# A change to a kernel

A Trainium2 kernel in raw Bass. Each change is traced through the code before it is run; then its result is given, and at the end why.

## The inputs

From the reference program:

~~~python
D_MODEL = 1024
BATCH = 1
SEQ = 1024
DEPTH = 1
DEC_BATCH = 8
DEC_SEQ = 4
PAST_LEN = 4096
PAGE_SIZE = 128
N_HEADS = 8
QK_NOPE = 64
QK_ROPE = 32
V_DIM = 64
Q_LORA = 384
KV_LORA = 256
CONV_DIM = 512
CONV_WIDTH = 31
D_FF = 2816
N_MEM = 256
MEM_HEADS = 4
MEM_HEAD_DIM = D_MODEL // MEM_HEADS
ROPE_BASE = 10000.0
EPS = 1e-6
QUERY_BLOCK = 128
NEG_INF = -1e30
ATTN_SCALE = (QK_NOPE + QK_ROPE) ** -0.5
MEM_SCALE = MEM_HEAD_DIM ** -0.5
D_IN = Q_LORA + KV_LORA + QK_ROPE + 2 * CONV_DIM
D_MIX = N_HEADS * V_DIM + CONV_DIM
kernel_name = 'hymba_mla_conformer_macaron_decoder_step'
~~~

The reference program's inputs, by name, type and shape:

~~~text
x_prompt: float32 [1, 1024, 1024]
x_sample: float32 [8, 4, 1024]
mem_prompt: float32 [1, 256, 1024]
cache_kv_latent: float32 [1, 320, 128, 256]
cache_k_rope: float32 [1, 320, 128, 32]
state_conv: float32 [1, 8, 30, 512]
cache_mem_k: float32 [1, 8, 256, 4, 256]
cache_mem_v: float32 [1, 8, 256, 4, 256]
page_table: int32 [8, 32]
ffn1_norm: float32 [1, 1024]
ffn1_w_gate: float32 [1, 1024, 2816]
ffn1_w_up: float32 [1, 1024, 2816]
ffn1_w_down: float32 [1, 2816, 1024]
mix_norm: float32 [1, 1024]
w_in: float32 [1, 1024, 1696]
q_norm: float32 [1, 384]
w_q_up: float32 [1, 384, 768]
kv_norm: float32 [1, 256]
w_k_up: float32 [1, 256, 8, 64]
w_v_up: float32 [1, 256, 8, 64]
conv_w: float32 [1, 31, 512]
conv_b: float32 [1, 512]
conv_ln_g: float32 [1, 512]
conv_ln_b: float32 [1, 512]
w_out: float32 [1, 1024, 1024]
cross_norm: float32 [1, 1024]
mem_norm: float32 [1, 1024]
w_cq: float32 [1, 1024, 1024]
w_mk: float32 [1, 1024, 1024]
w_mv: float32 [1, 1024, 1024]
w_co: float32 [1, 1024, 1024]
ffn2_norm: float32 [1, 1024]
ffn2_w_gate: float32 [1, 1024, 2816]
ffn2_w_up: float32 [1, 1024, 2816]
ffn2_w_down: float32 [1, 2816, 1024]
final_norm: float32 [1024]
~~~

## The kernel

This version passes the check below. Parts that the changes do not touch are left out, as marked.

~~~python
from contextlib import ExitStack
import numpy as np
import concourse.bass as bass
from concourse import mybir
F32 = mybir.dt.float32
F32R = mybir.dt.float32r
I32 = mybir.dt.int32
ALU = mybir.AluOpType
ACT = mybir.ActivationFunctionType
AX_X = mybir.AxisListType.X
P = 128
D_MODEL = 1024
# ... lines 13 to 40 left out
QT = SEQ // P
# ... lines 42 to 44 left out
KH = KC // 2
# ... lines 46 to 126 left out
def hybrid_layer(nc, a, o):
    ctx = ExitStack()
    with ctx:
# ... lines 130 to 176 left out
        def late_tiles(tag, squares, factors, sums, roots):
            return dict(sq=at("sq" + tag, [P, NTT, TT], squares), rs=at("rs" + tag, [P, NTT, TT], factors),
# ... lines 179 to 186 left out
        for n, name in enumerate(("A22", "A11", "S3", "A21", "A12", "S1", "S2")):
# ... lines 188 to 243 left out
        pt_t = [at("pt_t%d" % n, [P, SEQ], off) for n, off in enumerate((-(-k_end // 32) * 32 + 12 * SEQ, -(-k_end // 32) * 32 + 16 * SEQ, raw_off, raw_off + 4096))]
# ... lines 245 to 251 left out
        c_nat = [at("c_nat%d" % n, [P, ROW_KEYS, KV_LORA], off) for n, off in enumerate(c_off)]
# ... lines 253 to 304 left out
        ring = [at("ring%d" % n, [P, D_MODEL], off) for n, off in
                enumerate((raw_off + 4096, x_end, const_off + 4 * C_COS, const_off + 4 * C_COS + 4096, raw_off, lo_off, lo_off + 4096))]
# ... lines 307 to 319 left out
        xt_done, xt_act, xt_dve = sem("xt_done_setup_ps_and_y_pe"), sem("xt_and_y_act"), sem("xt_and_y_dve")
# ... lines 321 to 369 left out
        y_pe, y_act, y_dve = (xt_done, 2 * (QT + 1) + 2), (xt_act, 0), (xt_dve, 2 * (QT + 1))
# ... lines 371 to 381 left out
        for i, (t, hs) in enumerate(SETS):
# ... lines 383 to 400 left out
        FIRST_HEADS = [i for i, (rope, _, tt) in enumerate(QG) if not rope and tt == 0][-1] + 1
# ... lines 402 to 457 left out
        class Norm:
            s_sq, s_ms, s_rt, s_rs, s_xn, s_hi, s_lo = (
                sem("norm_" + s) for s in ("squares", "sums", "roots", "recips", "scaled", "hi", "lo"))
            def __init__(self, n, width, g0, tiles, nt, src, hi, lo, by_plane, second):
                self.second = second
                self.n, self.width, self.g0, self.tiles, self.nt = n, width, g0, tiles, nt
                self.src, self.hi, self.lo = src, hi, lo
                self.of, self.ot, self.oh = norm_ends
                norm_ends[0] += n * len(tiles)
                norm_ends[1] += len(tiles)
                self.lows_here = n * len(tiles) - (len(tiles) if second else 0)
                norm_ends[2] += n * len(tiles)
                self.split_order = ([(tt, k) for k in range(n) for tt in range(NTT)] if by_plane else
                                    [(tt, k) for tt in range(NTT) for k in range(n)])
            def scaled_all(self):
                return self.s_xn, self.of + self.n * len(self.tiles)
            def split_planes(self, k):
                return self.s_lo, self.oh + max(i for i, (_, kk) in enumerate(self.split_order) if kk <= k) + 1
            def split_all(self):
                return self.s_lo, self.oh + self.lows_here
            def squares(self, act, tt):
                c0, w = self.tiles[tt]
                for k in range(self.n):
                    i = self.of + tt * self.n + k
                    sq = tt * self.n + k
                    if sq >= 3 or self.second:
                        act.wait_ge(self.s_ms, max(i - 2, self.of))
                    act.activation(self.nt["sq"][:, sq % 3, 0:w], self.src(k, c0, w), ACT.Square).then_inc(self.s_sq, 1)
            def root(self, act, tt):
# ... lines 487 to 489 left out
                w = self.tiles[tt][1]
                act.activation(self.nt["rt"][:, tt % 2, 0:w], ps[:, 6 + tt % 2, 0:w], ACT.Sqrt,
                               bias=epsc[:, 0:1], scale=1.0 / self.width).then_inc(self.s_rt, 1)
            def highs(self, act):
                for tt, k in self.split_order:
                    c0, w = self.tiles[tt]
                    act.wait_ge(self.s_xn, self.of + tt * self.n + k + 1)
                    act.activation(self.hi(k, c0, w), self.src(k, c0, w), ACT.Copy).then_inc(self.s_hi, 1)
            def sum(self, pe, tt):
                w = self.tiles[tt][1]
# ... lines 500 to 506 left out
            def lows(self, pool):
                for i, (tt, k) in enumerate(self.split_order[:self.lows_here]):
                    c0, w = self.tiles[tt]
# ... lines 510 to 512 left out
            def last_lows(self, dve, done):
                for i, (tt, k) in list(enumerate(self.split_order))[self.lows_here:]:
                    c0, w = self.tiles[tt]
# ... lines 516 to 518 left out
            def recip(self, dve, tt):
                w = self.tiles[tt][1]
# ... lines 521 to 524 left out
            def scaled(self, dve, tt):
                c0, w = self.tiles[tt]
# ... lines 527 to 616 left out
        EARLY_TOK = (NTT - 1) * TT // P
        class Halves(LateNorm):
            EDGES = [("S1", j) for j in range(KH)]
            SUM_HIGHS = [(name, j) for name in ("S1", "S2", "S3", "S4") for j in range(KH)]
            COPIES = [(name, j) for name in ("S1", "S3") for j in range(KH)]
            SUMS = [(name, j) for j in range(KH) for name in ("S1", "S2")] + [(name, j) for name in ("S3", "S4") for j in range(KH)]
            POOL_LOWS = [(name, j) for name in ("S1", "S3", "S4") for j in range(KH)]
# ... lines 624 to 627 left out
            def __init__(self, nth, g0, nt, parts):
                LateNorm.__init__(self, g0, nt, None, None, split=False)
                self.nth, self.oh = nth, norm_ends[2]
                self.highs, self.dve_lows = parts + self.SUM_HIGHS, parts + [("S2", j) for j in range(KH)]
# ... lines 632 to 638 left out
            def high_known(self, name, j):
                return self.s_hi, self.oh + self.highs.index((name, j)) + 1
            def copy_known(self, name, j):
                return self.s_copied, self.nth * len(self.COPIES) + self.COPIES.index((name, j)) + 1
            def sum_known(self, name, j):
                return self.s_summed, self.nth * len(self.SUMS) + self.SUMS.index((name, j)) + 1
            def low_known(self, name, j):
                if (name, j) in self.POOL_LOWS:
                    return self.s_pool_low, self.nth * len(self.POOL_LOWS) + self.POOL_LOWS.index((name, j)) + 1
                return self.s_lo, self.oh + self.dve_lows.index((name, j)) + 1
# ... lines 649 to 654 left out
            def copies(self, act, name, of):
                for j in range(KH):
                    act.activation(op_v[name][:, j, :], self.x_part(of, j), ACT.Copy, scale=self.gain(of, j)).then_inc(self.s_copied, 1)
            def sum_highs(self, act, name):
                for j in range(KH):
                    act.wait_ge(*self.sum_known(name, j))
                    act.activation(op_hi[name][:, j, :], op_v[name][:, j, :], ACT.Copy).then_inc(self.s_hi, 1)
            def summed_with(self, dve, name, of, held, op, j):
                dve.scalar_tensor_tensor(out=op_v[name][:, j, :], in0=self.x_part(of, j), scalar=self.gain(of, j),
                                         in1=op_v[held][:, j, :], op0=ALU.mult, op1=op).then_inc(self.s_summed, 1)
            def first_sums(self, dve):
                for j in range(KH):
                    dve.wait_ge(*self.copy_known("S1", j))
                    self.summed_with(dve, "S1", "A21", "S1", ALU.add, j)
                    dve.wait_ge(*self.sum_known("S1", j))
                    self.summed_with(dve, "S2", "A11", "S1", ALU.subtract, j)
            def second_sums(self, dve):
                for j in range(KH):
                    dve.wait_ge(*self.copy_known("S3", j))
                    self.summed_with(dve, "S3", "A11", "S3", ALU.subtract, j)
            def last_sum(self, dve, j):
                dve.wait_ge(*self.sum_known("S2", j))
                self.summed_with(dve, "S4", "A12", "S2", ALU.add, j)
            def sum_low(self, eng, name, j, done):
                eng.wait_ge(*self.high_known(name, j))
                eng.tensor_tensor(op_lo[name][:, j, :], op_v[name][:, j, :], op_hi[name][:, j, :].bitcast(F32),
                                  ALU.subtract).then_inc(done, 1)
            def second_low(self, dve, j):
                dve.wait_ge(*self.sum_known("S4", j))
                self.sum_low(dve, "S2", j, self.s_lo)
                if j == KH - 1:
                    dve.nop().then_inc(self.s_lo, len(self.highs) - len(self.dve_lows))
            def pool_lows(self, pool, name):
                for j in range(KH):
                    self.sum_low(pool, name, j, self.s_pool_low)
            def quarter_factors(self, q):
                return self.s_rs, self.ot + (1, 2, 3, 3)[q]
        class FirstHalves(Halves):
            def __init__(self, nth, g0, nt):
                Halves.__init__(self, nth, g0, nt, [(q, k) for q in range(4) for k in range(KC)])
            def part(self, q, k):
                name, c0 = self.QUARTER[q][k // KH]
                return name, slice(c0, c0 + QW)
            def high(self, act, q, k):
                name, cols = self.part(q, k)
                act.activation(op_hi[name][:, k % KH, cols], x_res[:, k, q * QW:(q + 1) * QW], ACT.Copy,
                               scale=gains[:, self.g0 + k:self.g0 + k + 1]).then_inc(self.s_hi, 1)
            def low(self, dve, q, k):
                name, cols = self.part(q, k)
                dve.wait_ge(*self.high_known(q, k))
                dve.scalar_tensor_tensor(out=op_lo[name][:, k % KH, cols], in0=x_res[:, k, q * QW:(q + 1) * QW],
                                         scalar=gains[:, self.g0 + k:self.g0 + k + 1],
                                         in1=op_hi[name][:, k % KH, cols].bitcast(F32), op0=ALU.mult,
                                         op1=ALU.subtract).then_inc(self.s_lo, 1)
            def plane_waits(self, pe, q, k):
                pe.wait_ge(*self.low_known(q, k))
            def squares(self, act, i):
                w = TOK[i][1]
                act.activation(x_in[0:w, i, :], x_in[0:w, i, :], ACT.Square,
                               accum_out=x_stats[0:w, 0, i:i + 1]).then_inc(self.s_sq, 2 if i < QT else KC)
# ... lines 715 to 722 left out
            def spread(self, pe, tt):
# ... lines 724 to 726 left out
                for i, (c0, w) in enumerate(TOK):
# ... lines 728 to 738 left out
            def bank_free(self, pe, q):
                if q >= 2:
                    pe.wait_ge(self.s_rs, (3, 2)[q - 2])
        class SecondHalves(Halves):
            ORDER = [0, 4, 1, 5, 2, 6, 3, 7]
            LAST = KH - 1
            def __init__(self, nth, g0, nt):
                Halves.__init__(self, nth, g0, nt, [(name, j) for j in range(KH - 1) for name in ("A11", "A21", "A12")] +
# ... lines 747 to 749 left out
            def squares(self, act, n, added, value):
                for tt in range(NTT):
                    act.wait_ge(added, value + NTT * n + tt + 1)
                    x = x_res[:, self.ORDER[n], tt * TT:(tt + 1) * TT]
                    if n == 0:
                        act.activation(self.nt["acc"][:, tt, :], x, ACT.Square).then_inc(self.s_acc, 1)
                    else:
                        act.wait_ge(self.s_acc, self.of + NTT * (n - 1) + tt + 1)
                        act.activation(self.nt["sq"][:, tt, :], x, ACT.Square).then_inc(self.s_sq, 1)
                if n == 0:
                    act.nop().then_inc(self.s_sq, NTT)
# ... lines 761 to 768 left out
            def act(self, act, added, value):
                for j in range(KH):
                    if j == self.LAST:
                        self.highs_ahead(act)
                    self.squares(act, 2 * j, added, value)
                    self.part_high(act, "A11", j)
                    self.part_high(act, "A21", j)
                    if j == self.LAST:
                        act.wait_ge(added, value + NTT * KC)
                        self.part_high(act, "A12", j)
                        self.part_high(act, "A22", j)
                        self.squares(act, 2 * j + 1, added, value)
                    else:
                        self.squares(act, 2 * j + 1, added, value)
                        self.part_high(act, "A12", j)
# ... lines 784 to 811 left out
            def bank_free(self, pe, q):
                if q >= 2:
                    pe.wait_ge(self.s_rt, self.ot + (3, 2)[q - 2])
        class SevenFFN:
# ... lines 816 to 822 left out
            OPERAND = ["A11", "A12", "S3", "S2", "S1", "A22", "S4"]
# ... lines 824 to 843 left out
            (products, evicted, acted, summed, down_done, added) = (
                sem("seven_" + x) for x in ("products", "evicted", "acted", "weight_sums", "down", "added"))
# ... lines 846 to 848 left out
            def __init__(self, nth, u0, norm, nxt, wg, wu, wd):
                self.nth, self.norm, self.nxt, self.u0 = nth, norm, nxt, u0 - FF_LEAD
                self.landed0 = 0 if nth == 0 else FF_LOADS + (u0 - U_WIN) // 2
# ... lines 852 to 854 left out
            def plain_event(self, c, name):
                return self.evicted, self.nth * self.TOTAL_EV + c * len(self.PLAIN_EVENTS) + self.PLAIN_EVENTS.index(name) + 1
            def plain_act(self, c, name):
                return self.acted, self.nth * self.TOTAL_ACT + c * len(self.PLAIN_ACTS) + self.PLAIN_ACTS.index(name) + 1
            def plain_product(self, c, u, q):
                return self.products, self.nth * self.TOTAL_MM + 16 * c + 4 * u + q + 1
# ... lines 861 to 870 left out
            def event(self, g, c, name):
                return self.evicted, self.nth * self.TOTAL_EV + self.EV0 + self.N_EV * (2 * g + c) + self.EVENTS.index(name) + 1
            def act_done(self, g, c, name):
                return self.acted, self.nth * self.TOTAL_ACT + self.ACT0 + self.N_ACT * (2 * g + c) + self.ACTS.index(name) + 1
            def product_done(self, g, c, unit, s):
                return self.products, self.nth * self.TOTAL_MM + self.MM0 + self.N_MM * (2 * g + c) + 2 * unit + s + 1
# ... lines 877 to 880 left out
            def sum_done(self, g, c, unit):
                return self.summed, 8 * (self.GROUPS - 1) * self.nth + 8 * (g - 1) + 4 * c + self.SUM_AT[unit]
            def down_unit(self, view, g, n):
                return past(view, self.UNITS * g + 15 + n)
            def tile_added(self, g, i):
                return self.added, self.N_TILES * (self.GROUPS * self.nth + g) + i + 1
            def tile_done(self, g, i):
                return self.down_done, self.N_TILES * (self.GROUPS * self.nth + g) + i + 1
# ... lines 889 to 928 left out
            def plain_products(self, pe, c, u, q, free=None, planes=range(KH), starts_unit=False):
# ... lines 930 to 933 left out
                for k in planes:
                    if c == 0:
                        self.norm.plane_waits(pe, q, KH * (u % 2) + k)
# ... lines 937 to 944 left out
                if planes[-1] == KH - 1:
                    mm.then_inc(self.products, 1)
            def unit_known(self, pe, c, u):
                pe.wait_ge(*self.plain_unit(self.low, c, u))
            def pe(self, pe, opening, closing=None):
                def first_waits(unit, s, k):
                    if s == 0 and self.OPERAND[unit][0] == "S":
                        pe.wait_ge(*self.norm.low_known(self.OPERAND[unit], k))
                def chunk(g, c, first):
# ... lines 954 to 967 left out
                    for unit in range(7):
# ... lines 969 to 971 left out
                        for s in range(2):
# ... lines 973 to 985 left out
                            mm.then_inc(self.products, 1)
                def down(g, last, plain=False):
                    tiles, banks = self.tiles_of(last, plain)
                    in_order = tiles[0] == (0, 0)
                    opened, freed_by = set(), {2: "silu_second0", 3: "silu_second1", 0: "up_first0", 1: "up_first1",
                                               4: "low_first0", 5: "low_first1", 6: "low_second0", 7: "low_second1"}
                    def bank_free(bank):
                        if plain and bank in self.PLAIN_GATE:
                            return self.plain_act(1, "silu%d" % self.PLAIN_GATE.index(bank))
                        if plain:
                            return self.plain_event(1, "low%d" % self.PLAIN_UP.index(bank))
                        return self.act_done(g, 1, freed_by[bank]) if bank in (2, 3) else self.event(g, 1, freed_by[bank])
                    def plane(i, c):
                        mb, tt = tiles[i]
# ... lines 1000 to 1002 left out
                        if c == 0:
# ... lines 1004 to 1006 left out
                            else:
                                pe.wait_ge(*bank_free(banks[i]))
# ... lines 1009 to 1028 left out
                    for i in range(4, self.N_TILES):
                        plane(i, 0)
                        plane(i, 1)
                        if last and closing and i >= self.N_TILES - 6:
                            closing(i - self.N_TILES + 6)
                def plain():
                    opening()
# ... lines 1036 to 1048 left out
            def tiles_of(self, last, plain):
                if last and self.nth:
                    return self.LAST_TILES, self.LAST_BANKS
                return (self.PLAIN_TILES if last or plain else self.TILES), self.TILE_BANKS
            def weight_high(self, act, g, c, unit, waits):
                for known, value in waits:
                    act.wait_ge(known, value)
                h = self.home(c, unit)
                src = home_v[h] if unit in self.SUM_AT else self.raw(unit)
                act.activation(home_hi[h][:, :], src[:, :], ACT.Copy).then_inc(self.high[0], 1)
            def direct_high(self, act, g, c, unit):
                n = 7 * c + unit
                self.weight_high(act, g, c, unit, [self.raw_landed(1 if unit == self.UP2 else 0, g, c),
                                                   past(self.used, self.UNITS * g + n - 4)])
            def plain_high(self, act, c, u, *free):
                act.wait_ge(*self.raw_landed(u // 2, 0, c))
                for known, value in free:
                    act.wait_ge(known, value)
                n = 4 * c + u
                if n >= HOMES:
                    act.wait_ge(*past(self.used, FF_LEAD + n - 4))
                act.activation(home_hi[self.plain_home(c, u)][:, :], self.plain_raw(u), ACT.Copy).then_inc(self.high[0], 1)
            def sum_high(self, act, g, c, unit):
                self.weight_high(act, g, c, unit, [self.sum_done(g, c, unit)])
            def down_high(self, act, g, n):
                act.wait_ge(*self.raw_landed(n // 2, g, 2))
                self.home_free(act, g, 14 + n)
# ... lines 1076 to 1082 stand in the diff
                        out = f_silu[:, q, :] if q < 2 else f_part[q - 2][:, :]
                        act.activation(out, ps[:, self.PLAIN_GATE[q], 0:QW], ACT.Silu).then_inc(self.acted, 1)
                def plain_highs(c):
                    for q in range(4):
                        act.wait_ge(*self.plain_event(c, "gated%d" % q))
                        act.activation(f_ghi[:, c, q * QW:(q + 1) * QW], ps[:, self.PLAIN_UP[q], 0:QW], ACT.Copy).then_inc(self.acted, 1)
                def plain():
                    opening()
                    plain_silus(0)
# ... lines 1092 to 1097 stand in the diff
                    plain_silus(1)
                    self.down_high(act, 0, 1)
                    plain_highs(1)
                    self.down_high(act, 0, 2)
                    self.down_high(act, 0, 3)
                    self.norm.sum_highs(act, "S4")
                    self.direct_high(act, 1, 0, self.GATE1)
                    self.direct_high(act, 1, 0, self.GATE2)
                    self.sum_high(act, 1, 0, self.W_T3)
                def chunk(g, c, first, last):
                    self.sum_high(act, g, c, self.W_T1)
                    self.sum_high(act, g, c, self.W_T2)
                    for s in range(2):
                        act.wait_ge(*self.product_done(g, c, self.GATE1, s))
                        act.activation(f_copy[:, c, HW + s * QW:HW + (s + 1) * QW], ps[:, s, 0:QW], ACT.Copy).then_inc(self.acted, 1)
                    self.direct_high(act, g, c, self.UP2)
                    self.sum_high(act, g, c, self.W_T4)
                    for s in range(2):
                        act.wait_ge(*self.product_done(g, c, self.W_T3, s))
                        act.activation(f_copy[:, c, s * QW:(s + 1) * QW], ps[:, 4 + s, 0:QW], ACT.Copy).then_inc(self.acted, 1)
                    def part(s):
                        act.wait_ge(*self.product_done(g, c, self.W_T2, s))
                        act.activation(f_part[s][:, :], ps[:, s, 0:QW], ACT.Copy).then_inc(self.acted, 1)
# ... lines 1121 to 1155 left out
                if self.nth == 0:
# ... lines 1157 to 1168 left out
                for n_last, (mb, tt) in enumerate(LAST_BLOCKS):
                    x = x_res[:, mb, tt * TT:(tt + 1) * TT]
                    act.wait_ge(*self.last_freed(n_last))
                    act.wait_ge(*self.tile_added(g, self.N_TILES - 6 + n_last))
                    act.activation(self.nxt.nt["sq"][:, tt, :], x, ACT.Square).then_inc(self.nxt.s_sq, 1)
                    act.wait_ge(self.nxt.s_sq, self.nxt.of + NTT * (KC - 2) + n_last + 1)
                    act.activation(x, x, ACT.Copy, scale=gains[:, G_FINAL + mb:G_FINAL + mb + 1]).then_inc(y_gained[0], 1)
                    closing(n_last)
            def last_freed(self, n_last):
                mb, tt = LAST_BLOCKS[n_last]
                if mb == KC - 2:
                    return self.nxt.s_acc, self.nxt.of + NTT * (KC - 3) + tt + 1
                return self.nxt.s_acc, self.nxt.of + NTT * (KC - 2) + LAST_BLOCKS.index((mb - 1, tt)) + 1
            def dve(self, dve, closing=None):
                def plain_chunk(c):
                    def evict(name, out, a, b, op, *waits):
                        for known, value in waits:
                            dve.wait_ge(known, value)
                        dve.tensor_tensor(out, a, b, op).then_inc(self.evicted, 1)
                    G, U = ([ps[:, bank, 0:QW] for bank in banks] for banks in (self.PLAIN_GATE, self.PLAIN_UP))
                    silu = [f_silu[:, 0, :], f_silu[:, 1, :], f_part[0][:, :], f_part[1][:, :]]
                    cols = [slice(q * QW, (q + 1) * QW) for q in range(4)]
                    if c == 0:
# ... lines 1192 to 1198 stand in the diff
                              self.plain_act(c, "high%d" % q))
                    for q in range(4):
                        evict("up%d" % q, U[q], U[q], f_rs[:, cols[q]], ALU.mult, self.plain_product(c, 3, q))
                        evict("gated%d" % q, U[q], U[q], silu[q], ALU.mult, self.plain_event(c, "up%d" % q), self.plain_act(c, "silu%d" % q))
# ... lines 1203 to 1208 stand in the diff
                    plain_chunk(0)
                    plain_chunk(1)
                    for i, (mb, tt) in enumerate(self.PLAIN_TILES):
                        down_add(0, i, mb, tt, self.TILE_BANKS[i])
                        if i in (3, 5, 7, 9):
                            if i == 3:
                                dve.wait_ge(*self.plain_product(1, 2, 3))
                            self.norm.last_sum(dve, (i - 3) // 2)
                        if i in (12, 14, 16, 18):
                            self.norm.second_low(dve, (i - 12) // 2)
                def chunk(g, c, first):
                    X, W, Z, V = ([ps[:, b + s, 0:QW] for s in range(2)] for b in (0, 2, 4, 6))
                    rs_first, rs_second = ([f_rs[:, h + s * QW:h + (s + 1) * QW] for s in range(2)] for h in (0, HW))
                    def evict(name, out, a, b, op, *waits):
                        for known, value in waits:
                            dve.wait_ge(known, value)
                        dve.tensor_tensor(out, a, b, op).then_inc(self.evicted, 1)
                    for s in range(2):
                        waits = [self.product_done(g, c, self.GATE2, s), self.act_done(g, c, "copy1_%d" % s)]
                        if c:
                            waits.append(self.event(g, 0, "low_second%d" % s))
                        else:
# ... lines 1231 to 1263 left out
                def group(g, first, last):
                    chunk(g, 0, first)
                    chunk(g, 1, first)
                    if not last:
                        for i, (mb, tt) in enumerate(self.TILES):
# ... lines 1269 to 1271 left out
                    if self.nth == 0:
# ... lines 1273 to 1275 left out
                    for i, (mb, tt) in enumerate(self.LAST_TILES):
# ... lines 1277 to 1284 left out
                        elif n_last >= 0:
# ... lines 1286 to 1289 left out
                            closing(n_last)
                self.groups(dve, plain, group)
            def pool(self, pool):
# ... lines 1293 to 1325 left out
                def plain():
# ... lines 1327 to 1329 left out
                    self.norm.pool_lows(pool, "S1")
                    down_low(0, 0)
                    self.norm.pool_lows(pool, "S3")
                    for n in range(1, 4):
                        down_low(0, n)
                    self.norm.pool_lows(pool, "S4")
# ... lines 1336 to 1352 left out
        class OutProjection:
            mm_done, taken = sem("linear_mm"), sem("linear_taken")
            BLOCKS = 2 * KC
            def __init__(self, nth, name, u0, nxt, hi, lo):
                self.nxt, self.u0, self.o, self.hi, self.lo = nxt, u0, nth * NTT * self.BLOCKS, hi, lo
# ... lines 1358 to 1400 left out
            def act(self, act):
                for mb in range(KC):
                    self.nxt.taken_up(act, mb, self.taken, self.o + 2 * NTT + NTT * KC + NTT * mb)
        class PairedProjection:
# ... lines 1405 to 1410 left out
            def load(self, sp, n):
                for q, landed in enumerate((w_landed[n % 2], self.landed[n % 2][0])):
# ... lines 1413 to 1441 left out
            def act(self, act):
                self.nxt.act(act, self.taken, self.at)
# ... lines 1444 to 1453 left out
        ffn1_n = FirstHalves(0, G_FFN1, nt_in)
        mix_n = LateNorm(G_MIX, nt_block, h_high, h_low)
        ffn1 = SevenFFN(0, 0, ffn1_n, mix_n, a["ffn1_w_gate"][0], a["ffn1_w_up"][0], a["ffn1_w_down"][0])
# ... lines 1457 to 1479 left out
        X_TURNS = [0, 1, 2, 3, 4, 5, 8, 6, 7]
        X_BANKS = {i: ((4, 5), (6, 7))[n % 2] for n, i in enumerate(X_TURNS)}
        X_AFTER = {i: X_TURNS[n - 2] for n, i in enumerate(X_TURNS) if n >= 2}
        X_OF_WINDOW = [(0, 1, 2), (3, 4), (5, 8, 6), (7,)]
        X_LOADS = [((0,), x_parts[0]), ((1,), x_parts[1]), ((2,), x_parts[2]), ((3, 4), x_parts[3]), ((5,), x_parts[4]), ((8,), x_landed[1]),
                   ((6, 7), x_landed[0])]
        def x_taken(i):
            return xt_dve, 2 * (X_TURNS.index(i) + 1)
# ... lines 1488 to 1493 left out
        def _(sp):
            sp.dma_start(ident, a["const"][:, C_IDENT:C_IDENT + P]).then_inc(const_in, 16)
            sp.dma_start(vrows[G_FFN1:G_FFN1 + 8, :], a["ffn1_norm"].rearrange("a (k p) -> (a k) p", p=P)).then_inc(const_in, 16)
            for n, (tiles, landed) in enumerate(X_LOADS):
                i = tiles[0]
                if i == QT:
                    sp.dma_start(x_in[0:NS, i, :], a["x_sample"].rearrange("b t d -> (b t) d")).then_inc(landed, 16)
                else:
                    sp.dma_start(x_in[:, i:i + len(tiles), :],
                                 a["x_prompt"][0, i * P:(i + len(tiles)) * P, :].rearrange("(t p) d -> p t d", p=P)).then_inc(landed, 16)
                if n == 2:
                    ffn1.gate_load(sp, 0)
                elif n == 3:
                    ffn1.up_load(sp, 0)
            sp.dma_start(ones, a["const"][:, C_ONES:C_ONES + P]).then_inc(table_in, 16)
            ffn1.loads(sp)
# ... lines 1510 to 1517 left out
            for m, cols in enumerate([0, P, 2 * P, 3 * P, 4 * P, KR0]):
                if m < 2:
                    sp.wait_ge(w_used, U_WIN - 4 + m)
                    sp.wait_ge(*ffn1.down_unit(ffn1.low, ffn1.GROUPS - 1, 1 + 2 * m))
# ... lines 1522 to 1524 left out
                if m == 1:
                    sp.wait_ge(*ffn1.done())
# ... lines 1527 to 1534 left out
            for s, name in enumerate(("w_k_up", "w_v_up")):
# ... lines 1536 to 1610 left out
            for n, g in enumerate((25, 28)):
# ... lines 1612 to 1621 left out
            for i, (c0, w) in enumerate(TOK):
# ... lines 1623 to 1631 left out
        def _(pool):
# ... lines 1633 to 1643 left out
            ffn1.pool(pool)
# ... lines 1645 to 1654 left out
            for k in range(3):
# ... lines 1656 to 1662 left out
                for n, (src, hi, lo) in enumerate(parts):
# ... lines 1664 to 1666 left out
            for h in range(UNITS):
# ... lines 1668 to 1675 left out
                index = bass.IndirectOffsetOnAxis(ap=rows[:, h:h + 1], axis=0)
                pool.indirect_dma_start(c_nat[slot(h)[0]][:, :, :].rearrange("p k c -> p (k c)"), None, c_rows, index)\
# ... lines 1678 to 1680 left out
                pool.indirect_dma_start(kr_nat[:, h % 2, :], None, kr_rows, index).then_inc(kr_in[h % 2], 16)
# ... lines 1682 to 1695 left out
        def _(pe):
            def x_turned(i):
                c0, w = TOK[i]
                pe.wait_ge(*next((landed, 16) for tiles, landed in X_LOADS if i in tiles))
                if i in X_AFTER:
                    pe.wait_ge(*x_taken(X_AFTER[i]))
                for b, bank in enumerate(X_BANKS[i]):
                    for k in range(4):
                        f0 = (4 * b + k) * P
                        mm = pe.transpose(ps[:, bank, k * P:k * P + w], x_in[0:w, i, f0:f0 + P], ident[0:w, 0:w])
                    mm.then_inc(xt_done, 1)
            def first_row_turned():
                pe.transpose(ps[:, 0, 0:8], vrows[0:8, :], ident[0:8, 0:8]).then_inc(xt_done, 1)
            def rows_turned():
                pe.wait_ge(gains_in_d, 16 * 11)
                pe.wait_ge(*x_taken(7))
                pe.transpose(ps[:, 7, 0:N_G], vrows[:, :], ident[0:N_G, 0:N_G])
                for k in range(4):
                    mm = pe.transpose(ps[:, 7, P + k * 32:P + k * 32 + CONV_WIDTH], cwrows[:, k * P:(k + 1) * P],
                                      ident[0:CONV_WIDTH, 0:CONV_WIDTH])
                mm.then_inc(xt_done, 1)
            def opening():
                def products(u, q, planes=range(KH), starts_unit=False):
                    ffn1.plain_products(pe, 0, u, q, None, planes, starts_unit)
                pe.wait_ge(const_in, 16 * 2)
                first_row_turned()
                for i in range(3):
                    x_turned(i)
                pe.wait_ge(gains_in, 1)
                ffn1.unit_known(pe, 0, 0)
                products(0, 0, starts_unit=True)
                x_turned(3)
                x_turned(4)
                ffn1.unit_known(pe, 0, 1)
                products(1, 0)
# ... lines 1731 to 1759 stand in the diff
                pe.wait_ge(w_split, U_WIN + 2 * m + s + 1)
                for tt in range(NTT):
                    pe.wait_ge(z_dve, NTT * (2 * m + s) + tt + 1)
                    for k in range(KC):
                        mm = mix_n.product(pe, ps[:, NTT * s + tt, 0:TT], s, k, tt)
                    mm.then_inc(z_mm, 1)
            for s in range(2):
                in_unit(0, s)
                mix_n.sums_after(pe, s)
            with pe.Fori(1, 3) as m:
                for s in range(2):
                    in_unit(m, s)
            pe.wait_ge(z_dve, 8 * NTT)
            def keys_turned_rope(tt):
                c0, w = TILES[tt]
                if tt >= 2:
                    pe.wait_ge(kr_done, tt - 1)
                pe.matmul(ps[0:QK_ROPE, 6 + tt % 2, 0:w], rot, z[QK_NOPE:QK, 5, c0:c0 + w], start=True, stop=True).then_inc(krot_mm, 1)
            def kv_turned(i):
                c0, w = TOK[i]
                if i == 0:
                    pe.wait_ge(q_n.s_rt, q_n.ot + NTT)
# ... lines 1782 to 1895 left out
            def scores(i):
# ... lines 1897 to 1899 left out
                for g, h in enumerate(hs):
# ... lines 1901 to 1933 left out
            def values(sets):
# ... lines 1935 to 1939 left out
                heads = [(i, g * (t + 1), h) for i in sets for g, h in enumerate(SETS[i][1])]
                for n in range(0, len(heads), 2):
                    p = heads[n][2] % 4 // 2
                    for kb in range(t + 1):
                        pe.wait_ge(pt_ev, max(TURNS_BEFORE[i] + (b0 + kb) // 4 + 1 for i, b0, _ in heads[n:n + 2]))
                        for e, (i, b0, h) in enumerate(heads[n:n + 2]):
# ... lines 1946 to 1986 left out
            def d_scores(h):
# ... lines 1988 to 1991 left out
                for part, turns in enumerate(((0, 1, 2, 3), (4,), (5, 6, 7, 8))):
# ... lines 1993 to 2107 left out
            def mem_after(h, i):
                if h == 4 and i in (0, 2, 4, 7):
                    mem_turned((0, 2, 4, 7).index(i))
# ... lines 2111 to 2113 left out
                if i in at and (h >= UNITS or h >= 6 and h % 2 == 0):
                    p, piece = (h - 6) // 2 if h <= UNITS else h - UNITS + 5, at.index(i)
# ... lines 2116 to 2196 left out
            def x_turned(j):
                pe.wait_ge(xnorm, j + 1)
                if j:
                    pe.wait_ge(xt_ev, j)
                for n in range(4):
                    mm = pe.transpose(ps[:, 2, n * P:(n + 1) * P], xp[:, j % 2, n * P:(n + 1) * P], ident)
                mm.then_inc(xt_pe, 1)
# ... lines 2204 to 2257 left out
            for j in range(X_STEPS):
# ... lines 2259 to 2263 left out
                x_turned(j)
# ... lines 2265 to 2280 left out
            def y_sums(tiles, n_last):
                pe.wait_ge(fin_n.s_acc, fin_n.of + NTT * (KC - 2) + n_last + 1)
                for i in tiles:
# ... lines 2284 to 2286 left out
            def y_turned(i, n_last):
                c0, w = TOK[i]
                pe.wait_ge(*past(y_gained, NTT * (KC - 2) + n_last + 1))
                for q, taken in enumerate((y_act, y_dve)):
# ... lines 2291 to 2295 left out
            def closing(n_last):
# ... lines 2297 to 2306 left out
            def second_opening():
                for u in range(4):
                    ffn2.unit_known(pe, 0, u)
                    for q in range(4):
                        free = None
                        if u % 2 == 0 and (u == 0 or q < 2):
                            bank = (ffn2.PLAIN_GATE, ffn2.PLAIN_UP)[u // 2][q]
                            free = w_co.taken, w_co.at + NTT * (KC - 2) + bank + 1
                        elif u == 2:
                            ffn2_n.bank_free(pe, q)
                        ffn2.plain_products(pe, 0, u, q, free, starts_unit=(q == 0))
                    if u == 0:
                        ffn2_n.sum(pe, 0)
                        ffn2_n.sum(pe, 1)
                    elif u == 1:
                        ffn2_n.sum(pe, 2)
            ffn2.pe(pe, second_opening, closing)
        @block.scalar
        def _(act):
            for g, name, n in ((G_MIX, "mix_norm", 8), (G_CROSS, "cross_norm", 8), (G_MEM, "mem_norm", 8), (G_FFN2, "ffn2_norm", 8), (G_Q, "q_norm", 3),
                               (G_KV, "kv_norm", 2), (G_CONVB, "conv_b", 4), (G_LNG, "conv_ln_g", 4),
                               (G_LNB, "conv_ln_b", 4)):
                act.dma_start(vrows[g:g + n, :], a[name].rearrange("a (k p) -> (a k) p", p=P)).then_inc(gains_in_d, 16)
            act.dma_start(vrows[G_FINAL:G_FINAL + 8, :], a["final_norm"].rearrange("(k p) -> k p", p=P)).then_inc(gains_in_d, 16)
            act.dma_start(cwrows[:, :], a["conv_w"][0]).then_inc(gains_in_d, 16)
            act.wait_ge(eps_in, 1)
# ... lines 2333 to 2340 stand in the diff
                        if q == 0 and k == KH - 1:
                            ffn1.plain_high(act, 0, 1)
# ... lines 2343 to 2359 stand in the diff
                for tt in range(NTT):
                    act.wait_ge(gate_rs, NTT * j + tt + NTT + 1)
                    act.activation(sig_t[:, tt, :], sig_t[:, tt, :], ACT.Sigmoid).then_inc(u_sig, 1)
            def kv_taken(i):
                c0, w = TOK[i]
                act.wait_ge(kvt_pe, i + 1)
                act.activation(kv_stage[0:w, i, :], ps[0:w, 6 + i % 2, 0:KV_LORA], ACT.Copy).then_inc(kvt_act, 1)
                act.activation(kr_stage[0:w, i, :], ps[0:w, 6 + i % 2, 256:256 + QK_ROPE], ACT.Copy).then_inc(kvt_act, 1)
            act.wait_ge(z_dve, 8 * NTT)
            kv_n.squares(act, 0)
            kv_n.squares(act, 1)
            kv_n.root(act, 0)
            kv_n.squares(act, 2)
            kv_n.root(act, 1)
            sigmoids(0)
            kv_n.root(act, 2)
            q_n.squares(act, 0)
            q_n.squares(act, 1)
            q_n.root(act, 0)
            q_n.squares(act, 2)
            q_n.root(act, 1)
            sigmoids(1)
            q_n.root(act, 2)
# ... lines 2383 to 2421 left out
            for i, (rope, n, tt) in enumerate(QG):
# ... lines 2423 to 2627 left out
            def y_root_of(part):
                act.wait_ge(*past(y_pe, Y_SUMS[part]))
                tiles = slice(0, EARLY_TOK) if part == 0 else slice(EARLY_TOK, QT + 1)
                act.activation(small[:, tiles], ps[:, 6, tiles], ACT.Sqrt, bias=epsc[:, 0:1], scale=1.0 / D_MODEL).then_inc(y_root[0], 1)
# ... lines 2632 to 2636 left out
            def closing(n_last):
                if n_last == 4:
                    y_root_of(0)
                    y_half(0)
                    y_half(1)
                elif n_last == 5:
                    for i in range(2, EARLY_TOK):
                        y_half(i)
                    y_root_of(1)
                    for i in range(EARLY_TOK, QT + 1):
                        y_half(i)
            def second_opening():
                act.wait_ge(w_co.mm_done, w_co.mm + NTT * KC)
                ffn2.plain_high(act, 0, 3)
                ffn2_n.root(act, 0)
                ffn2_n.root(act, 1)
                ffn2_n.copies(act, "S1", "A22")
                ffn2_n.root(act, 2)
                ffn2_n.copies(act, "S3", "A21")
                ffn2.plain_high(act, 1, 0)
                ffn2.plain_high(act, 1, 1)
            ffn2.act(act, second_opening, closing)
        @block.vector
        def _(dve):
            steps.mark(dve.memset(x_stats[:, 0, :], 1.0))
# ... lines 2662 to 2669 stand in the diff
                        dve.tensor_copy(x_res[:, 4 * b:4 * b + 4, c0:c0 + w],
                                        ps[:, bank, :].rearrange("p (k n) -> p k n", k=4)[:, :, 0:w]).then_inc(xt_dve, 1)
                if q == 0:
                    dve.wait_ge(gains_in, 1)
                for k in range(KC):
                    ffn1_n.low(dve, q, k)
            dve.wait_ge(xt_done, 2 * (QT + 1) + 2)
            dve.tensor_copy(gains[:, 8:N_G], ps[:, 7, 8:N_G]).then_inc(gains_in, 1)
            dve.tensor_copy(conv_w0[:, :, :], ps[:, 7, P:2 * P].rearrange("p (k n) -> p k n", k=4)[:, :, 0:CONV_WIDTH])\
               .then_inc(gains_in, 1)
            ffn1_n.spread_recip(dve)
            ffn1.dve(dve)
            steps.mark(dve.memset(c_snat[:, :], 0.0))
            steps.mark(dve.memset(kr_s[:, :], 0.0))
            steps.mark(dve.tensor_copy(conv_w[:, :, :], conv_w0[:, :, :]))
            dve.nop().then_inc(z_dve, 2 * NTT)
            dve.nop().then_inc(u_mul, 4)
            dve.nop().then_inc(gate_rs, NTT)
            rs = mix_n.rs
            steps.mark(dve.memset(uy[:, 1:5, 0:PAST], 0.0))
            def z_scaled(m, s, tt):
                dve.wait_ge(z_mm, 2 * NTT * m + NTT * s + tt + 1)
                dve.tensor_tensor(z[:, bass.ds(2 * m + s, 1), tt * TT:(tt + 1) * TT], ps[:, NTT * s + tt:NTT * s + tt + 1, 0:TT],
# ... lines 2693 to 2729 left out
            for tt, (c0, w) in enumerate(TILES):
# ... lines 2731 to 3102 left out
            def closing(n_last):
# ... lines 3104 to 3113 left out
            ffn2.dve(dve, closing)
# ... lines 3115 to 3122 left out
def kernel(**inputs):
# ... lines 3124 to 3133 left out
    outs = [nc.dram_tensor(f"out_{i}", s, F32, kind="ExternalOutput").ap() for i, s in enumerate(_OUTS)]
# ... lines 3135 to 3137 left out
~~~

## The check

Each version is built for the chip and then run in the instruction-level simulator with its race detector on. The run must end, and the outputs must be finite and agree with the reference within bounds. A version can fail by a data race, a semaphore race, a deadlock, NaN or inf, wrong values, a read of memory that it has not written, or a refusal by the build. The simulator fills memory that was never written with NaN and refuses most reads of bytes that still belong to an earlier tile.

## Change 1, to the kernel above

~~~diff
--- before.py
+++ after.py
@@ -1076,7 +1076,7 @@
                 act.activation(home_hi[2 + n][:, :].rearrange("p (c m) -> p c m", c=2),
                                f_raw[:, n // 2, :].rearrange("p (c m) -> p c m", c=2)[:, :, n % 2 * 256:(n % 2 + 1) * 256],
                                ACT.Copy).then_inc(self.high[0], 1)
-            def act(self, act, opening, closing=None):
+            def act(self, act, opening, closing=None, copies=None):
                 def plain_silus(c):
                     for q in range(4):
                         act.wait_ge(*self.plain_event(c, "gate%d" % q))
@@ -1092,6 +1092,8 @@
                     self.plain_high(act, 1, 2)
                     self.plain_high(act, 1, 3)
                     plain_highs(0)
+                    if copies:
+                        copies()
                     for name in ("S1", "S2", "S3"):
                         self.norm.sum_highs(act, name)
                     self.down_high(act, 0, 0)
@@ -1192,7 +1194,7 @@
                         self.norm.recips(dve)
                     for q in range(4):
                         evict("gate%d" % q, G[q], G[q], f_rs[:, cols[q]], ALU.mult, self.norm.quarter_factors(q), self.plain_product(c, 1, q))
-                    if c == 0:
+                    if c == 0 and self.nth:
                         self.norm.first_sums(dve)
                     def low(q):
                         evict("low%d" % q, f_glo[:, c, cols[q]], U[q], f_ghi[:, c, cols[q]].bitcast(F32), ALU.subtract,
@@ -1203,6 +1205,8 @@
                         if q:
                             low(q - 1)
                     low(3)
+                    if c == 0 and self.nth == 0:
+                        self.norm.first_sums(dve)
                     if c == 0:
                         self.norm.second_sums(dve)
                 def plain():
@@ -1731,29 +1735,29 @@
                 x_turned(5)
                 ffn1.unit_known(pe, 0, 3)
                 products(2, 0)
-                products(3, 0)
                 x_turned(8)
                 x_turned(6)
+                products(3, 0)
                 products(0, 1)
+                x_turned(7)
                 products(1, 1)
-                x_turned(7)
                 products(2, 1)
                 products(3, 1)
                 pe.wait_ge(*x_taken(7))
+                products(0, 2)
+                products(1, 2)
                 rows_turned()
-                for q in (2, 3):
-                    products(0, q)
-                for q in (2, 3):
-                    products(1, q, starts_unit=(q == 2))
+                products(0, 3)
+                products(1, 3, starts_unit=True)
                 ffn1_n.spread(pe, 0)
                 pe.wait_ge(gains_in, 3)
                 ffn1_n.spread(pe, 1)
                 ffn1_n.spread(pe, 2)
-                for u in (2, 3):
-                    for q in (2, 3):
-                        if u == 2:
-                            ffn1_n.bank_free(pe, q)
-                        products(u, q, starts_unit=(q == 2))
+                for q in (3, 2):
+                    ffn1_n.bank_free(pe, q)
+                    products(2, q, starts_unit=(q == 3))
+                for q in (2, 3):
+                    products(3, q, starts_unit=(q == 2))
                 pe.wait_ge(table_in, 16)
             ffn1.pe(pe, opening)
             def in_unit(m, s):
@@ -2333,8 +2337,13 @@
             act.activation(x_stats[:, 2, 15:16], epsc[:, 0:1], ACT.Copy)
             act.wait_ge(gains_in, 1)
             def first_opening():
+                def squares(i):
+                    act.wait_ge(xt_done, 2 * X_TURNS.index(i) + 3)
+                    ffn1_n.squares(act, i)
+                squares(0)
+                squares(1)
                 ffn1.plain_high(act, 0, 0)
-                for q in range(4):
+                for q, meanwhile in enumerate(((2,), (3,), (4, 5, 8), (6, 7))):
                     act.wait_ge(*x_taken(X_OF_WINDOW[q][-1]))
                     for k in range(KC):
                         ffn1_n.high(act, q, k)
@@ -2343,17 +2352,18 @@
                     if q == 0:
                         ffn1.plain_high(act, 0, 2)
                         ffn1.plain_high(act, 0, 3)
-                    for i in X_OF_WINDOW[q]:
-                        ffn1_n.squares(act, i)
+                    for i in meanwhile:
+                        squares(i)
                 ffn1_n.spread_root(act)
                 for tt in range(NTT):
                     ffn1_n.root(act, tt)
                 ffn1.plain_high(act, 1, 0)
                 ffn1.plain_high(act, 1, 1)
+            def first_copies():
                 act.wait_ge(xt_done, 2 * (QT + 1) + 2)
                 ffn1_n.copies(act, "S1", "A22")
                 ffn1_n.copies(act, "S3", "A21")
-            ffn1.act(act, first_opening)
+            ffn1.act(act, first_opening, copies=first_copies)
             mix_n.roots(act)
             act.nop().then_inc(u_sig, NTT)
             def sigmoids(j):
@@ -2662,8 +2672,8 @@
             steps.wait()
             dve.wait_ge(xt_done, 1)
             dve.tensor_copy(gains[:, 0:8], ps[:, 0, 0:8]).then_inc(gains_in, 1)
-            for q in range(4):
-                for n, i in enumerate(X_OF_WINDOW[q]):
+            for q, tiles in enumerate(((0, 1, 2), (3, 4, 5), (8, 6), (7,))):
+                for i in tiles:
                     c0, w = TOK[i]
                     for b, bank in enumerate(X_BANKS[i]):
                         dve.wait_ge(xt_done, 2 * X_TURNS.index(i) + b + 2)
~~~

### Trace

**Step 1. The hunks in order.**
- `SevenFFN.act` gains `copies=None`, called after `plain_highs(0)`.
- DVE, `plain_chunk(0)`: `first_sums` moves behind `low(3)` when `nth == 0` (`op_v` S1/S2, `s_copied`, `s_summed`).
- PE `opening`: the order of `x_turned(8/6/7)`, `products` and `rows_turned` alters, with the place of `starts_unit` and the order of `bank_free` (banks 0 to 7, `products`, `xt_done`, `s_rs`).
- ACT `first_opening`: squares 0 and 1 run earlier, and all squares wait on tile-level counts of `xt_done`; copies become `first_copies`.
- DVE x eviction: tile 5 is taken ahead of the lows of quarter 1.

**Step 2. Do the new square waits cover the transposes?** `squares` writes `x_in[0:w, i, :]` in place, while PE transposes read it. `first_row_turned` brings `xt_done` to 1, and each tile adds 2 (one per bank). The tile at turn n is complete at 1 + 2(n+1) = 2n+3, exactly `2 * X_TURNS.index(i) + 3`. Tile 0 needs 3, tile 3 needs 9, tile 8 (turn 6) needs 15, tile 7 (turn 8) needs 19. Matmuls complete in program order, as the Trainium skill's TensorE page states, so the count means what it says. The x_in write-after-read is closed by that wait.

**Step 3. Are all squares made, in the same order?** The list is 0, 1, then (2), (3), (4,5,8), (6,7): nine tiles, old order 0,1,2,3,4,5,8,6,7. `s_sq` rises 2 per prompt tile and 8 for the sample tile, 24 in all as before, with the same partial sums. `x_stats` is set to 1.0 by DVE; `steps.wait()` precedes the DVE copy that raises `gains_in`, and ACT has `act.wait_ge(gains_in, 1)` before `first_opening`. The accumulator column is therefore ordered after the memset.

**Step 4. DVE eviction order.** The new tuples give 0,1,2 | 3,4,5 | 8,6 | 7, which is `X_TURNS`. `x_taken(i)` counts in that order, so its meaning stands. Quarters have 264 columns if the 1056 tokens are split by four. Quarter 1 spans 264 to 527, tiles 2 to 4, taken before its highs by `x_taken(4)`; quarter 2 ends at 791, within tile 6. The early tile 5 writes columns 640 to 767, outside what the quarter 1 highs read.

**Step 5. Can the opening deadlock?** Three queues, by hand.
- Start: PE turns 0, 1 and 2; tile 2 needs `x_taken(0)`. DVE gives it without ACT. ACT's `squares(0)` (3) and `squares(1)` (5) are met, and `plain_high(0,0)` follows.
- Quarter 0: ACT waits for `x_taken(2)`, makes the highs and unit highs 1, 2, 3, then `squares(2)` at 7, already reached. DVE makes the lows of 0. PE runs `products(0,0)`, turns 3 (needs taken 1) and 4 (taken 2), runs `products(1,0)`, then turns 5 (taken 3).
- Middle: DVE takes 3, 4, 5. Tile 5's transpose needs only taken 3 and products of quarter 0. ACT's quarter 1 needs taken 4, then `squares(3)` at 9, met. PE turns 8 (taken 4) and 6 (taken 5); taken 5 no longer waits on the lows of 1.
- Late: `products(0,1)` needs the lows of 1, which need ACT's highs of 1: available. `x_turned(7)` needs `x_taken(8)`, next on DVE after those lows.
- Last: DVE takes 8 and 6, waits for the highs of 2, which need taken 6; then takes 7. ACT's quarter 3 needs taken 7, whose transpose depends on `products(0,1)`. Squares 6 and 7 need 17 and 19, both passed.

No edge points backward.

**Step 6. PSUM banks.** X tiles use 4,5 and 6,7; tile 7 (n=8) uses 4,5. `products(0,2)` still follows `pe.wait_ge(*x_taken(7))`, so every x bank has been read out. The bank numbers of `PLAIN_GATE` and `PLAIN_UP` are in lines left out. Could `rows_turned`, which writes bank 7, now overwrite gate quarter 2? The old order ran the quarter 2 and 3 gate products after `rows_turned` and before `gains_in` 3, so a gate in bank 7 would already have overwritten the rows before DVE read them. The passing kernel thereby shows that the gates lie elsewhere.

**Step 7. `bank_free` reversed.** `(3, 2)[q - 2]` asks `s_rs` 3 for q=2 and 2 for q=3. Roots read `ps[:, 6 + tt % 2]`: bank 6 for tt 0 and 2, bank 7 for tt 1. The gate fits up quarter 3 in bank 7, free after the second factor, and quarter 2 in bank 6, free after the third. Taking q=3 first waits only for 2; each product keeps its own wait. The gains rows in bank 7 were read by `gains_in` 3 before `spread(pe, 1)`.

**Step 8. Does the counter `products` still identify products?** `plain_product(0,u,q)` is 4u+q+1, though PE runs another order. New order: eight products of quarters 0 and 1, then (0,2),(1,2),(0,3),(1,3),(2,3),(2,2),(3,2),(3,3).
- Gate waits are 5+q. (1,0) is 2nd and (1,1) is 6th, both covered. (1,2) is 10th and (1,3) 12th, above waits 7 and 8, so the count alone does not prove them. The other wait, `quarter_factors(q)`, needs `s_rs` 3, whose spread follows (1,3) on PE. Covered through the root.
- Up waits are 13+q: (3,0) 4th, (3,1) 8th, (3,2) 15th = 15, (3,3) 16th = 16. Covered, and (2,q) comes earlier.

**Step 9. `starts_unit`.** Its body is left out. Each unit still carries it once. If it tells that earlier units are used, it must follow their last product: (1,3) follows (0,3); (2,3) follows (1,3); (3,2) follows both (2,3) and (2,2). ACT's `plain_high(1,0)` comes after the roots, which depend on a spread later than (1,3); `plain_high(1,1)` may need (2,3), gated by `s_rs` 2, which ACT's roots, issued before, supply. No cycle.

**Step 10. The delayed copies and first sums.** ACT now runs `plain_silus(0)`, the highs of units 2 and 3, `plain_highs(0)`, copies, then `sum_highs`. `plain_highs(0)` waits for `gated` events, issued by DVE ahead of `first_sums`; `low(q)` waits for those highs; `low(3)` precedes `first_sums`, which waits for `copy_known("S1", j)`. ACT reaches the copies without anything from the sums. `sum_highs` was already behind `plain_highs(0)`, so Pool's `pool_lows` gets no new cycle.

**Step 11. Could the copies read an altered `x_res`?** `down_add` updates it on DVE only after both plain chunks. Inside `plain_chunk(0)`, `first_sums` waits for the S1 copies and `second_sums` for the S3 copies, so both reads finish earlier. S1 precedes S2 through `sum_known`; counters `s_copied` and `s_summed` keep their order. `op_v` addresses are left out; the copies remain after ACT's squares and after `xt_done` 20.

**Step 12. The second FFN and names.** `ffn2.act(act, second_opening, closing)` leaves `copies` None; its `first_sums` keep the old place through `c == 0 and self.nth`. `first_copies` is defined before use. No new operand forms appear.

**Step 13. Weighing.** No fault was found. The riskiest new access is the in-place square of `x_in` beside transposes still running, closed by `act.wait_ge(xt_done, 2 * X_TURNS.index(i) + 3)`. What remains open is the unseen body of `starts_unit` and the buffer aliases. The forecast is a pass.

Verdict before the run: it passes the check (chance of passing: 86 in 100).

### Result

The version failed with a data race.

~~~text
RaceCondition: Single-core race (core 0)
WRITE(op_lo_S1_88) without proper synchronization with prior op READ(op_v_S1_89) which is DVE instruction #73, but this WRITE is only synchronized with DVE instructions through #72.
Prior Instruction I-16662 : DVE TensorScalarPtr wait:S[halves_summed]>=1 out=[dt.float32@op_v_S2_92_set:[[2112, 128], [1, 528]]] in=[dt.float32@x_res_49_set:[[8448, 128], [1, 528]], dt.float32@gains_53_set:[[65, 128], [1, 1]], dt.float32@op_v_S1_89_set:[[2112, 128], [1, 528]]] op0=AluOpType.mult reverse0=False op1=AluOpType.subtract reverse1=False apply_transpose=False is_tensor_scalar_addr=False is_scalar_tensor_tensor=True is_tensor_tensor_scan=False negate_second_output=False  update:S[halves_summed]++1
Current Instruction I-752 :  PL TensorTensor wait:S[norm_hi]>=33 out=[dt.float32r@op_lo_S1_88_set:[[2112, 128], [1, 528]]] in=[dt.float32@op_v_S1_89_set:[[2112, 128], [1, 528]], dt.float32@op_hi_S1_87_set:[[2112, 128], [1, 528]]] op=AluOpType.subtract  update:S[halves_pool_low]++1
~~~

## Trying a fix

The current instruction is Pool's `sum_low` for ("S1", 0): after `norm_hi` 33 it writes `op_lo_S1` over bytes of `op_v_S1`. The prior one is DVE's S2 subtract for j = 0, #73, which reads `op_v_S1`. High 33 needs only `sum_known("S1", 0)`, count 1, hence DVE through #72; the S2 sum is count 2. Formerly `first_sums` preceded the `gated` events that `plain_highs(0)` awaits, so every S1 high followed all first sums. Moving `first_sums` behind `low(3)` under `nth == 0` removed that order. A repair must put each S1 low after the S2 sum of the same plane. A wait in `pool_lows` guards the overwriting instruction and keeps the move. S2 lows already await the S4 sum; printed sums show no second reader of S3 or S4.

~~~diff
--- before.py
+++ after.py
@@ -687,4 +687,6 @@
             def pool_lows(self, pool, name):
                 for j in range(KH):
+                    if name == "S1":
+                        pool.wait_ge(*self.sum_known("S2", j))
                     self.sum_low(pool, name, j, self.s_pool_low)
             def quarter_factors(self, q):
~~~

Pool now waits for `halves_summed` 2, 4, 6 and 8 before the four S1 lows of the first FFN, each count reached after the matching S2 read. DVE raises the counter in order, and its first sums need ACT's copies but no Pool low, so no cycle appears. In the second FFN the same formula holds with its offset. The remaining risk is another buffer alias in left-out lines that relied on the early sums; it seems moderate. Chance of passing: 83 in 100.

The patched version passed the check.

The run confirms that the reported race is gone and that no other shows in the simulator; the patched version was not run on a chip. The wait cures the fault. The addresses of `op_lo_S1` and `op_v_S1` are in left-out lines; the message shows the overlap for plane 0, and that a wait per plane is enough for the others rests on the passing run. It gives up only the chance for an S1 low to precede the S2 sum of its plane; in the second FFN the old place of `first_sums` already gave that order. A wait before the S1 highs in ACT's `sum_highs` would also mend it. No hunk was tested alone.

## Why change 1 failed

A buffer that a compute instruction of another engine reads may be overwritten only after its last reader, and the overwrite must be ordered after that reader, by its own wait or through waits on other engines; order after the producer alone is not enough. The rule comes from the code and the message. Before the change, ACT's wait for the `gated` events protected these lines. The Trainium skill's architecture page calls unsynchronised access to the same memory a real hazard, so a run on a chip could compute wrong values, though timing might hide it (not run).

The trace in hindsight. Steps 10 and 11 stop short of the fault. Step 10 says "Pool's `pool_lows` gets no new cycle": it tested the move for deadlock and did not ask which reader of S1 the old `gated` wait had protected. Step 11 says "S1 precedes S2 through `sum_known`", which orders S2 after S1 but says nothing of Pool's later write.

The printed code gave a clue. `second_low` waits on `sum_known("S4", j)` before making S2's low, although that low needs no S4 value; S4 only reads `op_v["S2"]`. The wait makes sense if the low overwrites the sum. Pool's low of S1 had no matching wait on S2.

Step 13 was wrong: it found no fault and named the in-place square of `x_in` as the riskiest access, while the race lay in the moved `first_sums`. Step 6 closed the bank 7 question by inference from the passing kernel, and the run of the patched version agrees with it. The counts in steps 2, 3 and 8 recount correctly, and the patched version, which keeps all those edits, passed the simulator.

To carry over. When a block of DVE work is moved past an event that another engine waits on, list every later write, on any engine, that relied on that event to follow the block's reads, buffers overwritten in place included, besides testing for cycles.
